# A change to a kernel

A Trainium2 kernel in Tile. Each change is traced through the code before it is run; then its result is given, and at the end why.

## The inputs

From the reference program:

~~~python
D_MODEL = 2048
BATCH = 1
SEQ = 256
DEPTH = 1
CHUNK = 64
Q_BLOCK = 128
EPS = 1e-6
ROPE_THETA = 10000.0
RET_HEADS = 8
RET_QK_DIM = 128
RET_V_DIM = 256
RET_QK_W = RET_HEADS * RET_QK_DIM
RET_V_W = RET_HEADS * RET_V_DIM
MLA_HEADS = 16
Q_LORA = 512
KV_LORA = 512
QK_NOPE = 128
QK_ROPE = 64
V_HEAD = 128
MLA_QK_DIM = QK_NOPE + QK_ROPE
MLA_V_W = MLA_HEADS * V_HEAD
D_FF = 4 * D_MODEL
IN_SPLITS = (RET_QK_W, RET_QK_W, RET_V_W, RET_V_W, Q_LORA, KV_LORA, QK_ROPE, D_MODEL, D_MODEL)
N_IN = sum(IN_SPLITS)
kernel_name = "hybrid_retention_mla_gated_encoder"
_drawn_inputs = setup_inputs
def setup_inputs(seed: int = 0) -> dict:
    key = jax.random.key(seed)
    ks = jax.random.split(key, 20)
    f32 = jnp.float32
    def nrm(k, shape, fan_in):
        return jax.random.normal(k, shape, f32) * (fan_in ** -0.5)
    def gain(k, shape):
        return 1.0 + 0.02 * jax.random.normal(k, shape, f32)
    x = jax.random.normal(ks[0], (BATCH, SEQ, D_MODEL), f32)
    start = jax.random.randint(ks[1], (BATCH, 1), 0, 4096, dtype=jnp.int32)
    positions = (start + jnp.arange(SEQ, dtype=jnp.int32)[None, :]).astype(jnp.int32)
    return {
        "x": x,
        "positions": positions,
        "norm_mix_g": gain(ks[2], (DEPTH, D_MODEL)),
        "w_in": nrm(ks[3], (DEPTH, D_MODEL, N_IN), D_MODEL),
        "ret_norm_g": gain(ks[4], (DEPTH, RET_V_W)),
        "w_ret_o": nrm(ks[5], (DEPTH, RET_V_W, D_MODEL), RET_V_W),
        "q_a_norm_g": gain(ks[6], (DEPTH, Q_LORA)),
        "w_q_b": nrm(ks[7], (DEPTH, Q_LORA, MLA_HEADS * MLA_QK_DIM), Q_LORA),
        "kv_a_norm_g": gain(ks[8], (DEPTH, KV_LORA)),
        "w_kv_b": nrm(ks[9], (DEPTH, KV_LORA, MLA_HEADS * (QK_NOPE + V_HEAD)), KV_LORA),
        "w_mla_o": nrm(ks[10], (DEPTH, MLA_V_W, D_MODEL), MLA_V_W),
        "w_out": nrm(ks[11], (DEPTH, D_MODEL, D_MODEL), D_MODEL),
        "norm_mlp_g": gain(ks[12], (DEPTH, D_MODEL)),
        "w_up": nrm(ks[13], (DEPTH, D_MODEL, D_FF), D_MODEL),
        "w_down": nrm(ks[14], (DEPTH, D_FF, D_MODEL), D_FF),
        "norm_f_g": gain(ks[15], (D_MODEL,)),
    }
def setup_inputs(seed=0):
    import zlib
    import numpy as np
    out = dict(_drawn_inputs(seed))
    spreads = {}
    factors = {'norm_mix_g': 3.887,
     'ret_norm_g': 22.912,
     'q_a_norm_g': 24.533,
     'kv_a_norm_g': 26.908,
     'norm_mlp_g': 12.366,
     'norm_f_g': 20.905}
    for name, (base, spread) in spreads.items():
        noise = np.random.default_rng([zlib.crc32(name.encode()), seed]).standard_normal(out[name].shape)
        drawn = base * np.exp(spread * noise) if base else spread * noise
        out[name] = __import__('jax').numpy.asarray(drawn.astype(out[name].dtype))
    for name, factor in factors.items():
        out[name] = (out[name] * factor).astype(out[name].dtype)
    return out
~~~

## The kernel

This version passes the check below. Parts that the changes do not touch are left out, as marked.

~~~python
import math
from contextlib import ExitStack
import numpy as np
import concourse.bass as bass
import concourse.bacc as bacc
import concourse.tile as tile
from concourse import mybir
from concourse._compat import with_exitstack
from concourse.bass_utils import run_bass_kernel_spmd
F32 = mybir.dt.float32
F32R = mybir.dt.float32r
BF16 = mybir.dt.bfloat16
# ... lines 13 to 15 left out
P = 128
S = 256
D = 2048
KT = D // P
LORA = 512
LT = LORA // P
RH = 8
MH = 16
CHUNK = 64
DFF = 8192
FT = DFF // P
SU = 4
SJ = KT // 2
ST = SU * 1024 // P
EARLY, LATE = 3, 2
AHEAD = 4
MAKE = 7
SUMS = (0, 1, 2, 5, 8, 11, 13, 15, 17), (0, 1, 2)
TURN = 2, 3, 5, 6
MIDST = 0, 1, 2, 3, 5, 6
MANUAL = {getattr(mybir.EngineType, n) for n in ('Activation', 'DVE', 'PE', 'SP', 'Pool')}
SSF = 68
DP = FT // 2
KP = KT // 2
XC = 2, 10
EARLIES = 7, 15, 60
# ... lines 42 to 47 stand in the diff
LOWEST = -3.4e38
WARM = 8
MASKED = -3.0e38
MAGIC = 12582912.0
INV_2PI = float(np.float32(1.0 / (2.0 * math.pi)))
C1 = 6.25
C2 = 17.0 / 512.0
C3 = float(np.float32(2.0 * math.pi - C1 - C2))
PI_F = 3.1415925
V_MIX, V_RET, V_QA, V_KV, V_MLP, V_INV = 0, 16, 32, 36, 40, 56
N_VEC = 60
FIRSTS = 6
LEAD = S + FIRSTS * P
C_ID, C_MASK = 0, 128
# ... lines 62 to 92 left out
def block_kernel(ctx: ExitStack, tc: tile.TileContext, A):
    nc = tc.nc
    V, SC, G, PE = nc.vector, nc.scalar, nc.gpsimd, nc.tensor
    act = ctx.enter_context(tc.tile_pool(name="act", bufs=6))
    wp = ctx.enter_context(tc.tile_pool(name="wp", bufs=3))
    cp = ctx.enter_context(tc.tile_pool(name="cp", bufs=1))
    pmm = ctx.enter_context(tc.tile_pool(name="pmm", bufs=4, space=bass.MemoryType.PSUM))
    pat = ctx.enter_context(tc.tile_pool(name="pat", bufs=4, space=bass.MemoryType.PSUM))
    def big(name, dt=F32, shape=(P, KT, S)):
        return act.tile(list(shape), dt, tag="act16", name=name)
    class Pair:
        def __init__(self, name):
            self.t = [big(f"{name}{i}", F32R, (P, KT // 2, 2, S)) for i in range(2)]
        def both(self, k):
            return self.t[k // 8][:, k % 8].rearrange("p j n -> p (j n)")
        def hi(self, k, sl=slice(None)):
            return self.t[k // 8][:, k % 8, 0, sl]
        def lo(self, k, sl=slice(None)):
            return self.t[k // 8][:, k % 8, 1, sl]
# ... lines 112 to 117 stand in the diff
        def both(self, k):
            return self.t[:, k].rearrange("p j n -> p (j n)")
        def hi(self, k, sl=slice(None)):
            return self.t[:, k, 0, sl]
        def lo(self, k, sl=slice(None)):
            return self.t[:, k, 1, sl]
    def mmps(name):
        return pmm.tile([P, 512], F32, tag="mm", name=name)
    def atps(name):
        return pat.tile([P, 512], F32, tag="at", name=name)
    uid = [0]
    def wtile(kind, shape):
        uid[0] += 1
        dt, bufs = (F32, 5) if kind == "raw" else (F32R, 4)
        return wp.tile(shape, dt, tag=kind, bufs=bufs, name=f"{kind}{uid[0]}")
    def weights(src, shape, into=None):
        raw = wtile("raw", shape)
        hi, lo = into or (wtile(kind, shape) for kind in ("hi", "lo"))
# ... lines 136 to 139 left out
        V.tensor_tensor(out=lo, in0=raw, in1=hi.bitcast(F32), op=ALU.subtract)
# ... lines 141 to 154 left out
        for half, w in enumerate(ws):
            t_pass1(out, w, x, half * HK, HK, half == 0)
        for half, w in enumerate(ws):
            t_pass2(out, w, x, half * HK, HK, half == 1)
    def lora_pair(src, x, spare=False):
        hi, lo = weights(src, [P, 2, LT, P])
# ... lines 161 to 167 left out
    def n_unit(outs, src, x, k0, nk, start, stop):
        for kh in range(0, nk, 2):
            w = weights(src[:, kh : kh + 2], [P, 2, 512])
            first, last = start and kh == 0, stop and kh == nk - 2
            for t, out in enumerate(outs):
                n_tile(out, w, x, t, k0 + kh, 2, first, last)
# ... lines 174 to 181 left out
    def combine(pair, j, o, pool=None):
# ... lines 183 to 189 left out
            x, q = wtile("raw", [P, n, 2, 2, P]), wtile("raw", [P, n, 4, P])
        hi, lo = pair.span(2 * j, 2 * n)
# ... lines 192 to 197 left out
        V.tensor_tensor(out=a2, in0=a11, in1=a12, op=ALU.subtract)
        V.tensor_tensor(out=a5, in0=a11, in1=a21, op=ALU.subtract)
        yield
        V.tensor_tensor(out=a6, in0=a2, in1=a21, op=ALU.subtract)
        V.tensor_tensor(out=a4, in0=a6, in1=a22, op=ALU.add)
        yield
        split(o[:, :, 0], o[:, :, 1], q)
    class Combos:
        FORM = {2: 0, 5: 1, 6: 2, 4: 3}
        RAW = {1: (1, 0), 3: (0, 1), 7: (1, 1)}
        def __init__(self, name, pair):
            self.name, self.pair, self.t = name, pair, []
        def make(self, c):
            if c == 0:
                self.t.append(zx.tile([P, KT // 4, 2, 4, P], F32R, name=f"{self.name}0"))
            elif c == 2:
                self.t.append(big(f"{self.name}1", F32R, (P, KT // 4, 2, 4, P)))
            return combine(self.pair, 2 * c, self.t[-1][:, c % 2 * 2 : c % 2 * 2 + 2])
        def get(self, f, j):
            if f in self.RAW:
                k, t = self.RAW[f]
                ts = slice(t * P, (t + 1) * P)
                return self.pair.hi(2 * j + k, ts), self.pair.lo(2 * j + k, ts)
            o = self.t[j // 4][:, j % 4]
            return o[:, 0, self.FORM[f]], o[:, 1, self.FORM[f]]
    slot = [0]
    env = {}
    def rings(pool, more, sraw, forms, big=None):
        slot[0] = -1
        env.update(pool=pool, more=more, sraw=sraw, forms=forms, big=big)
    def pair(shape):
# ... lines 229 to 231 left out
            return [wtile(kind, shape) for kind in ("hi", "lo")]
# ... lines 233 to 240 left out
    class Step:
        def __init__(self, qs, src, x, j, between, end):
            self.qs, self.src, self.x, self.j, self.between, self.end = qs, src, x, j, between, end
            self.ws = {}
        def load(self, part):
            if part:
                return
            self.rb = wtile("raw", [P, 2, 512])
# ... lines 249 to 251 left out
                self.ra = wtile("raw", [P, 2, 512])
            nc.sync.dma_start(self.ra, self.src[:, :2])
            nc.sync.dma_start(self.rb, self.src[:, 2:])
            forms = env["forms"]
# ... lines 256 to 271 left out
        def mm(self, part):
            if part == 0:
                self.between()
            if part == 0 and self.j == 0:
                self.qs.update({f: (mmps if f in (3, 4, 2, 5) else atps)(f"zs{uid[0]}{f}") for f in (3, 4, 2, 5, 6, 1, 7)})
            hi, lo = self.ws.pop(part)
            first, last = self.j == 0, self.j == SJ - 1
            for f, i, o in PRODUCTS:
                if i == part:
                    ah, al = self.x.get(f, self.j)
                    q = self.qs[f]
                    PE.matmul(q, ah, hi[:, o], start=first, stop=False)
                    PE.matmul(q, al, hi[:, o], start=False, stop=False)
                    PE.matmul(q, ah, lo[:, o], start=False, stop=last)
            if part == 3 and last:
                self.end()
    ROLE = {(0, 0): 0, (0, 1): 1, (1, 0): 4, (1, 1): 7}
    class Banks:
# ... lines 290 to 295 stand in the diff
        def add(self, f, a, w):
            if f not in self.q:
                self.q[f] = (mmps if (f in ROLE.values()) == (self.half == 0) else atps)(f"{self.name}{self.half}{f}")
                start = True
            else:
                start = False
            self.left[f] -= 1
            q, (ah, al), (wh, wl) = self.q[f], a, w
            PE.matmul(q, ah, wh, start=start, stop=False)
            PE.matmul(q, ah, wl, start=False, stop=False)
            PE.matmul(q, al, wh, start=False, stop=self.left[f] == 0)
    class Tokens:
        def __init__(self, pair, j, sets):
            self.pair, self.j, self.sets = pair, j, sets
        def load(self):
            pass
        mix = prep = cut = load
        def block(self, k, t):
            ts = slice(t * P, (t + 1) * P)
            return self.pair.hi(2 * self.j + k, ts), self.pair.lo(2 * self.j + k, ts)
        def get(self, f):
            if f in Combos.RAW:
                return self.block(*Combos.RAW[f])
            c = self.sets[:, self.j]
            return c[:, 0, Combos.FORM[f]], c[:, 1, Combos.FORM[f]]
    class Eight:
        def __init__(self, banks, src, h, into=None):
            self.banks, self.src, self.h, self.into, self.raw, self.ws = banks, src, h, into, {}, {}
# ... lines 324 to 326 left out
            self.raw[part] = wtile("raw", [P, 2, 512])
# ... lines 328 to 339 left out
        def add(self, part, t, c):
            hi, lo = self.ws[part]
            i = c if part else 1 - c
            self.banks.add(ROLE[t, c], self.h.block(part, t), (hi[:, i], lo[:, i]))
        def mm(self, part):
            for t in range(2):
                for c in range(2):
                    self.add(part, t, c)
            self.ws.pop(part)
            self.after(part)
        def after(self, part):
            pass
    class Seven(Step):
        def __init__(self, banks, src, h, n, end=None):
            super().__init__(None, src, None, n, None, end)
            self.banks, self.h = banks, h
# ... lines 356 to 366 left out
        def mm(self, part):
            hi, lo = self.ws.pop(part)
            for f, i, o in PRODUCTS:
                if i == part:
                    self.banks.add(f, self.h.get(f), (hi[:, o], lo[:, o]))
            if part == 3 and self.end:
                self.end()
    def partial(banks, tmp):
# ... lines 375 to 381 stand in the diff
        SC.copy(q5, q[5])
        tt(f, q[2], e, ALU.subtract)
        yield
        tt(e, e, q5, ALU.subtract)
        tt(q5, q5, f, ALU.add)
        yield
    later = []
    def soon(n):
        for entry in list(later):
            entry[0] -= 1
            if entry[0] < 0:
                later.remove(entry)
                entry[1]()
    def stream(parts, after, before=lambda n: None):
        loaded = prepped = 0
        for n, (it, h) in enumerate(parts):
            ahead = AHEAD if n else 2
            before(n)
            while loaded < min(len(parts), n + ahead + 3):
                parts[loaded][0].load(parts[loaded][1])
                loaded += 1
            while prepped < min(len(parts), n + ahead + 1):
                parts[prepped][0].prep(parts[prepped][1])
                prepped += 1
            it.mm(h)
            after(n)
            soon(n)
    def product(parts, name, src, x, sets, tmp, at, done, order):
        count = sum(isinstance(p, Seven) for p, h in parts if h == 0)
# ... lines 411 to 417 stand in the diff
                if part:
                    for t in range(2):
                        for c in range(2):
                            later.append([2 * t + c, lambda t=t, c=c: done(banks, t, c, 2 * half + c)])
            s = list(range(sets.shape[1]))[: len(at[half])]
            n = [j for j in order if j not in s]
            for m in range(KP):
                if m in at[half]:
                    j = s.pop(0)
                    st = Seven(banks, src[half, j], Tokens(x, j, sets), count, end if m == max(at[half]) else None)
                    parts += [(st, h) for h in range(4)]
                    count += 1
                else:
                    j = n.pop(0)
                    st = Eight(banks, src[half, j], Tokens(x, j, sets))
                    parts += [(st, h) for h in range(2)]
            st.after = last
        return parts
    def s_end(qs, out, tmp, last):
        t3, e, f, q5 = (tmp[:, i] for i in range(4))
# ... lines 438 to 472 left out
        V.tensor_tensor(out=out, in0=ps[:, :S], in1=t, op=ALU.add)
# ... lines 474 to 477 left out
    def split(hi, lo, val, scale=None):
        if scale is None:
            SC.copy(hi, val)
            V.tensor_tensor(out=lo, in0=val, in1=hi.bitcast(F32), op=ALU.subtract)
        else:
            SC.activation(hi, val, AF.Copy, scale=scale)
            V.scalar_tensor_tensor(
                lo, in0=val, scalar=scale, in1=hi.bitcast(F32), op0=ALU.mult, op1=ALU.subtract
            )
# ... lines 487 to 495 left out
    rope_pool = rctx.enter_context(tc.tile_pool(name="rope", bufs=2))
# ... lines 497 to 499 left out
    for _ in range(WARM):
# ... lines 501 to 505 left out
    ip = ictx.enter_context(tc.tile_pool(name="ip", bufs=1))
    def mm3(out, st, mv, start=True, stop=True):
        (sh, sl), (mh, ml) = st, mv
        PE.matmul(out, sh, mh, start=start, stop=False)
        PE.matmul(out, sh, ml, start=False, stop=False)
        PE.matmul(out, sl, mh, start=False, stop=stop)
# ... lines 512 to 518 left out
    ident = con[:, C_ID : C_ID + P]
# ... lines 520 to 523 left out
    vec = cp.tile([P, N_VEC], F32, name="vec")
# ... lines 525 to 546 left out
        G.tensor_tensor(out=out, in0=out, in1=negh[:, :width], op=ALU.pow)
    rx = cp.tile([P, 2], F32, name="rx")
    def row(k):
        t = lead0[:, N_VEC:] if k == 0 else wtile("raw", [P, LEAD])
# ... lines 551 to 556 left out
    def lead():
# ... lines 558 to 560 left out
        for k in range(KT):
            t = rows[k]
            split(x.hi(k), x.lo(k), t[:, :S], scale=vec0[:, V_MIX + k : V_MIX + k + 1])
            hi, lo = (wtile(kind, [P, FIRSTS * P]) for kind in ("hi", "lo"))
            step = 3 if k < 2 else FIRSTS
            for j in range(0, FIRSTS, step):
                cs = slice(j * P, (j + step) * P)
# ... lines 568 to 589 left out
        for _ in turning:
            pass
    early = ip.tile([P, FIRSTS, S], F32, name="early")
# ... lines 593 to 601 left out
        SC.activation(sin, ang, AF.Sin, scale=sgn)
        SC.activation(cos, kk, AF.Sin, scale=-1.0, bias=halfpi)
# ... lines 604 to 613 left out
        elif n in (2, 3):
# ... lines 615 to 621 left out
    def rope(out, ps, cos, sin, step):
        n = ps.shape[1]
        tmp = rope_pool.tile([P, n, S], F32, tag="rope", bufs=1, name="rope")
# ... lines 625 to 633 left out
        V.tensor_tensor(out=out, in0=ps, in1=cos.to_broadcast([P, n, S]), op=ALU.mult)
        V.tensor_tensor(out=out, in0=out, in1=tmp, op=ALU.add)
    qk = big("qk", shape=(P, 2, RH, S))
    class Turned:
        def __init__(self, u):
            self.u, self.raw, self.ws = u, {}, {}
        def load(self, part):
            self.raw[part] = wtile("raw", [P, HK, P])
# ... lines 642 to 646 left out
        def mm(self, part):
            if part == 0:
                self.ps = atps(f"qk{self.u}")
            w = self.ws.pop(part)
            t_pass1(self.ps, w, x, part * HK, HK, part == 0)
            t_pass2(self.ps, w, x, part * HK, HK, part == 1)
            if part:
                h, i = divmod(self.u, 2)
                if i == 0:
                    vals[h] = rope_pool.tile([P, 2, S], F32, tag="val", bufs=2, name=f"val{h}")
                join(vals[h][:, i], self.ps)
                if i:
                    later.append([1, lambda: rope(qk[:, :, h], vals.pop(h), *tabs[0], 64)])
    vals = {}
    rv = big("rv", shape=(P, 2, D))
    def tokens(out, act):
        def done(banks, t, c, col):
            o = out[:, t, col * 512 : (col + 1) * 512]
            V.tensor_tensor(out=o, in0=banks.q[ROLE[t, c]], in1=banks.rest[t, c], op=ALU.add)
            later.append([1, lambda: SC.activation(o, o, act, scale=rx[:, t : t + 1])])
        return done
    def run(parts, after=lambda n: None, before=lambda: None):
# ... lines 669 to 673 left out
    def room(name, more, sraw, big=None):
        ctx = ExitStack()
        pool = ctx.enter_context(tc.tile_pool(name=name, bufs=1))
        tmp = pool.tile([P, 4, 512], F32, name=f"{name}sums")
        rings(pool, more, sraw, pool.tile([P, 2, 2, 512], F32, name=f"{name}forms"), big)
        return ctx, pool, tmp
    spare = big("sparea", F32R, (P, 2, 2, 1024))
    sums = big("sumsa", shape=(P, 8, 512))
    tmp = sums[:, :4]
    rings(None, 2, False, sums[:, 4:].rearrange("p (a b) n -> p a b n", a=2), spare)
    parts = [(t, h) for t in map(Turned, range(FIRSTS, 2 * RH)) for h in range(2)]
    making = iter([])
    def after(n):
        nonlocal making
        settle(n)
        if n in XC:
            i = 2 * XC.index(n)
            making = combine(x, i, xc[:, i : min(i + 2, 3)], ip)
# ... lines 692 to 698 left out
    def n_cols(name, src, x, c, between=()):
        pss = [mmps(f"{name}{c}{t}") for t in range(2)]
        todo = iter(between)
        for kq in range(4):
            n_unit(pss, src[4 * c + kq], x, 4 * kq, 4, kq == 0, kq == 3)
            fn = next(todo, None)
            if fn:
                fn()
        return pss
    with tc.tile_pool(name="rp", bufs=1) as rp:
# ... lines 709 to 711 left out
        def ret_gates():
            for g in range(RH // 2):
                pss = [mmps(f"rg{g}{t}") for t in range(2)]
                for kq in range(4):
                    for kh in range(2):
                        src = A["w_rg"][4 * g + kq][:, 2 * kh : 2 * kh + 2]
# ... lines 718 to 733 left out
        def ret_scores(h):
            q, k = qk[:, 0, h], qk[:, 1, h]
            qs, ks, _ = preps[h]
# ... lines 737 to 745 left out
        def ret_values(h):
# ... lines 747 to 754 left out
            on = rp.tile([P, 2, S], F32, tag="on", bufs=3, name=f"on{h}")
            mv = rp.tile([P, 2, 2], F32, tag="mv", bufs=2, name=f"mv{h}")
            rs = rp.tile([P, 2], F32, tag="rs", bufs=2, name=f"rsd{h}")
            for t in range(2):
                st = rp.tile([P, 6], F32, tag="st", bufs=2, name=f"st{h}{t}")
# ... lines 760 to 773 left out
        def ret_out(h):
# ... lines 775 to 777 left out
            pT = atps(f"rt{h}")
# ... lines 779 to 799 left out
        m1 = big("m1", shape=(P, 2, D))
        ret_out(RH - 2)
        ret_out(RH - 1)
    kctx, kp, tmp = room("kb", 2, False, spare)
# ... lines 804 to 806 left out
        V.tensor_tensor(out=p, in0=banks.q[ROLE[t, c]], in1=p, op=ALU.add)
        V.tensor_tensor(out=o, in0=o, in1=p, op=ALU.mult)
    parts = product([], "gr", A["w_gret"], x, xc, tmp, SEVEN["gr"], tokens(m1, AF.Sigmoid), range(KP))
    making = iter([])
    def after(n):
        nonlocal making
        if n == 20:
            making = combine(ry, 0, yc[:, :2], kp)
        elif n == 32 and yc.shape[1] > 2:
            making = combine(ry, 2, yc[:, 2:], kp)
# ... lines 817 to 820 left out
    with ExitStack() as mctx:
# ... lines 822 to 887 left out
        gm = big("gm", shape=(P, 2, D))
        kctx, kp, tmp = room("kc", 2, False)
        turning = None
        def after(n):
# ... lines 892 to 901 left out
        my = Pair("my")
# ... lines 903 to 918 left out
        def mla_scores(h):
# ... lines 920 to 930 left out
            parts = (slice(0, P), slice(P, 384))
# ... lines 932 to 936 left out
            for j, sl in enumerate(parts):
                SC.activation(
                    pr[:, sl], pr[:, sl], AF.Exp, bias=mx[:, j : j + 1],
                    accum_out=mx[:, 2 + j : 3 + j],
# ... lines 941 to 945 left out
        def mla_turn(h):
            pr = probs[h]
            pT = atps(f"mt{h}")
            for b in range(3):
                PE.transpose(pT[:, b * P : (b + 1) * P], pr[:, b * P : (b + 1) * P], ident)
            pt = mp.tile([P, P], F32, tag="pt", bufs=2, name=f"pt{h}")
            SC.copy(pt, pT[:, S:384])
            pp = mp.tile([P, 2, S], F32R, tag="pp", bufs=2, name=f"pp{h}")
            split(pp[:, 0], pp[:, 1], pT[:, :S])
            probs[h] = pt, pp
        def mla_values(h):
            pt, pp = probs.pop(h)
            vs, v1 = heads[h // 4, "v"]
            if h % 2 == 0:
                outs[h // 2] = atps(f"my{h}")
            pm = outs[h // 2]
            o = (h % 2) * S
            es = slice(h % 4 * P, (h % 4 + 1) * P)
            mm3(pm[:, o : o + S], (vs[:, 0, es], vs[:, 1, es]), (pp[:, 0], pp[:, 1]))
            PE.matmul(pm[:, o + P : o + S], v1[:, es], pt, start=False, stop=True, skip_group_check=True)
            if h % 2 == 1:
# ... lines 967 to 973 stand in the diff
            raw = rope_pool.tile([P, 2, S], F32, tag="val", bufs=2, name=f"raw{g}")
            for i, ps in lora_pair(A["w_qpe"][g // 2, :, j0 : j0 + 2], cq, g == 0):
                join(raw[:, i], ps)
                if i:
                    pe = mp.tile([P, 2, S], F32, tag="pe", bufs=2, name=f"pe{g}")
                    rope(pe, raw, *tabs[1], 32)
                    pes = vkp[:, 5 + g % 2].rearrange("p (i j n) -> p i j n", i=2, j=2)
                    for j, b in enumerate(sides):
                        SC.copy(pes[b, :, j], pe[b, :, P:])
# ... lines 983 to 990 left out
                yield
            for jj in range(2):
                js = slice(2 * jj, 2 * jj + 2)
                qh = []
                for i, ps in lora_pair(A["w_qn"][g, :, js], cq, g == jj == 0):
# ... lines 996 to 999 left out
                    split(qs[:, 0], qs[:, 1], q0[:, P:])
                    qh.append((q0[:, :P], qs))
                    yield
                for i, ps in lora_pair(A["w_kn"][g, :, js], ckv, g == jj == 0):
                    h = 4 * g + 2 * jj + i
# ... lines 1005 to 1007 left out
                    split(ks[:, 0], ks[:, 1], k0)
                    heads[h] = (*qh[i], k0[:, :P], ks)
                    yield
            pss = [mmps(f"v{g}{t}") for t in range(2)]
            for kh in range(2):
                n_unit(pss, A["w_v"][g, :, 2 * kh : 2 * kh + 2], ckv, 2 * kh, 2, kh == 0, kh == 1)
                yield
            vs = vkp[:, 2 * (g % 2) : 2 * (g % 2) + 2]
            split(vs[:, 0], vs[:, 1], pss[0])
            v1 = mp.tile([P, 512], F32, tag="v1", bufs=2, name=f"v1{g}")
# ... lines 1018 to 1024 stand in the diff
                mo[c] = [mmps(f"mo{c}{t}") for t in range(2)]
            for kps in (range(4), range(4, 6)):
                for c in range(2):
                    for kp in kps:
                        mo_part(c, kp)
                        yield
        SLOTS = (
# ... lines 1032 to 1034 left out
        def mla_attention(g):
            plan = {}
            slots = SLOTS[g == 3]
            for fn, when in zip((mla_scores, mla_turn, mla_values), slots):
                for i in range(4):
                    plan.setdefault(when[i], []).append((fn, 4 * g + i))
            for slot in range(max(plan) + 1):
                for fn, h in plan.get(slot, ()):
                    fn(h)
                yield
        def interleave(a, b):
            for _ in a:
                next(b, None)
            for _ in b:
                pass
# ... lines 1050 to 1120 stand in the diff
    def square(pair, ps):
        t = zp.tile([P, 2, S], F32, tag="hs", bufs=5, name=f"hs{pair}")
        SC.activation(t, ps.rearrange("p (j n) -> p j n", j=2), AF.Relu)
        store(pair, 0, t)
    class Unit:
        def __init__(self, i, order, between=None):
            self.i, self.order, self.between, self.raw, self.ws = i, order, between, {}, {}
        def load(self, part):
            self.raw[part] = wtile("raw", [P, HK, P])
            nc.sync.dma_start(self.raw[part], A["w_up"][self.i][:, part * HK : (part + 1) * HK])
        def prep(self, part):
            hi, lo = pair([P, HK, P])
            split(hi, lo, self.raw.pop(part))
            self.ws[part] = hi, lo
        def mm(self, part):
            if part == 0:
                self.ps = atps(f"z{self.i}")
            w = self.ws.pop(part)
            t_pass1(self.ps, w, hT, part * HK, HK, part == 0)
            t_pass2(self.ps, w, hT, part * HK, HK, part == 1)
            if part:
                self.evict()
            if self.between:
                self.between(part)
        def evict(self):
            pair, n = divmod(ST + self.i, 2)
            t = zp.tile([P, 2, S], F32, tag="hs", bufs=5, name=f"hs{pair}{n}")
            SC.copy(t, self.ps.rearrange("p (j n) -> p j n", j=2))
            def rest():
                SC.activation(t[:, :1], t[:, :1], AF.Relu)
                store(pair, n, t[:, :1])
# ... lines 1152 to 1154 left out
    def turn(u, jj):
        pT = atps(f"zt{u}{jj}")
        for j in range(2):
            kt = 2 * jj + j
            for t in range(2):
                o = j * S + t * P
                src = zo[:, 0, 2 * t + kt // 4, kt % 4 * P : kt % 4 * P + P]
                PE.transpose(pT[:, o : o + P], src, ident)
        square(4 * u + jj, pT)
    def step(u, j, qs):
        def end():
            sums = s_end(qs, zo[:, 0].rearrange("p (t c) n -> p t c n", t=2), zo[:, 1], u == SU - 1)
            next(sums)
            later.extend([d, lambda: next(sums)] for d in SUMS[u == SU - 1])
            turns.extend(lambda jj=jj: turn(u, jj) for jj in range(4))
        def between():
            if turns and j in TURN:
                turns.pop(0)()
        return Step(qs, A["w_up_s"][u, j], hc, j, between, end)
    def drain(n):
        def fn(part):
# ... lines 1176 to 1183 stand in the diff
        qs = {}
        for j in range(SJ):
            st = step(u, j, qs)
            for h in range(4):
                parts.append((st, h))
                if (u, j, h) in use:
                    un = Unit(units.pop(0), 0)
                    parts += [(un, 0), (un, 1)]
    assert not units
    for n, i in enumerate(range(FT - ST - LATE, FT - ST)):
        un = Unit(i, 0, drain(((0, 1), (1, 2))[n]))
        parts += [(un, 0), (un, 1)]
    reach = len(parts)
    combs, sets = {}, {}
    ssf = cp.tile([P, 2, SSF], F32, name="ssf")
    rf = cp.tile([P, 2], F32, name="rf")
    class Hidden:
        def __init__(self, j):
            self.j = j
# ... lines 1203 to 1228 left out
        def get(self, f):
            if f in Combos.RAW:
                return self.block(*Combos.RAW[f])
            i = {5: 0, 2: 1, 6: 2, 4: 3}[f]
            c = sets[self.j]
            return c[:, 0, i], c[:, 1, i]
    class Kept(Eight):
        def mm(self, part):
            pass
# ... lines 1238 to 1242 left out
        V.scalar_tensor_tensor(h, in0=p, scalar=rh2[:, t : t + 1], in1=h, op0=ALU.mult, op1=ALU.add)
    def finish(half, t, c, n, lo=0, hi=512):
        h = residual(half, t, c)[:, lo:hi]
        ps = both[half].q[ROLE[t, c]][:, lo:hi]
        V.scalar_tensor_tensor(h, in0=ps, scalar=rh2[:, t : t + 1], in1=h, op0=ALU.mult, op1=ALU.add)
        def square():
            SC.activation(ps, h, AF.Square, accum_out=ssf[:, t, n : n + 1])
        return square
    def scale(t, c):
        h = residual(0, t, c)
        V.tensor_tensor(out=h, in0=h, in1=gt[:, 0, c * 512 : (c + 1) * 512], op=ALU.mult)
# ... lines 1254 to 1258 left out
    def sums(t, n):
        r = rf[:, t : t + 1]
        if n == 2:
            V.reduce_sum(r, ssf[:, t, :3], axis=mybir.AxisListType.X)
            V.tensor_scalar(r, r, 1.0 / D, EPS, op0=ALU.mult, op1=ALU.add)
            return
        V.scalar_tensor_tensor(r, in0=ssf[:, t, n : n + 1], scalar=1.0 / D, in1=r, op0=ALU.mult, op1=ALU.add)
        if n == 4:
            G.tensor_tensor(out=r, in0=r, in1=negh[:, :1], op=ALU.pow)
    def normalize(t, lo, hi):
        r = rf[:, t : t + 1]
        o = hn2[:, t, lo:hi]
        if lo < 1024:
            SC.activation(o, o, AF.Copy, scale=r)
        else:
            V.scalar_tensor_tensor(o, in0=o, scalar=r, in1=gt[:, 0, lo:hi], op0=ALU.mult, op1=ALU.mult)
        nc.sync.dma_start(A["out"][t * P : (t + 1) * P, lo:hi], o)
    both = [Banks("dn", half, DP, len(at)) for half, at in enumerate(DS)]
    order = [*range(ST // 2, DP), *range(ST // 2)]
    orders = order, placed(order, DS[0], DS[1])
    hooks, kept, count = {}, [], 0
# ... lines 1280 to 1286 stand in the diff
            later.extend([2 * d + 1, lambda: next(sums)] for d in range(2))
            later.extend([2 * d + 5, lambda d=d: spread(d)] for d in range(2))
        for m, j in enumerate(orders[half]):
            if m == 1:
                hooks[len(parts)] = half
            if m in at:
                st = Seven(banks, A["w_down"][half, j], Hidden(j), count, end if m == max(at) else None)
                parts += [(st, h) for h in range(4)]
                count += 1
            elif half and m >= DP - KEPT:
                kept.append(Kept(banks, A["w_down"][half, j], Hidden(j), m != DP - 2))
                parts += [(kept[-1], h) for h in range(2)]
# ... lines 1299 to 1316 stand in the diff
            gt = big("gt", shape=(P, 2, D))
            G.dma_start(gt[:, 0], A["norm_f_g"].partition_broadcast(P))
        elif hooks.get(n) == 1:
            for t in range(2):
                for c in range(2):
                    def one(t=t, c=c):
                        later.append([1, finish(0, t, c, c)])
                    later.append([2 * t + c, one])
# ... lines 1325 to 1333 stand in the diff
    with tc.manual_schedule(engines=MANUAL):
        stream(parts, after, before)
        assert not later
        for t in range(2):
            for c in range(2):
                for d in kept:
                    for part in range(2):
                        d.add(part, t, c)
                if c == 0:
                    finish(1, t, 0, 2)()
# ... lines 1344 to 1347 left out
                    sums(t, 2)
                else:
                    halves = [finish(1, t, 1, 3, 0, 256)]
# ... lines 1351 to 1355 left out
        for lo, hi in ((1024, 1280), (0, 256), (1280, 2048), (256, 1024)):
# ... lines 1357 to 1360 left out
def _n_units(w):
    k, n = w.shape
    u = w.reshape(k // 512, 4, P, n // 512, 512).transpose(3, 0, 2, 1, 4)
    return np.ascontiguousarray(u.reshape(-1, P, 4, 512))
def _s_steps(w):
    k, n = w.shape
    b = w.reshape(k // 256, 2, P, n // 1024, 2, 512)
    q = np.stack([b[:, 0, :, :, 1], b[:, 1, :, :, 0], b[:, 1, :, :, 1], b[:, 0, :, :, 0]], axis=3)
    return np.ascontiguousarray(q.transpose(2, 0, 1, 3, 4))
def _cols(v):
    return np.asarray(v).reshape(-1, P).T
def kernel(x, positions, norm_mix_g, w_in, ret_norm_g, w_ret_o, q_a_norm_g, w_q_b,
# ... lines 1373 to 1386 left out
    ins = {
        "x": x2,
        "lead": np.ascontiguousarray(np.concatenate(vecs + [lead.reshape(P, -1)], axis=1)),
        "positions": np.ascontiguousarray(np.asarray(positions).reshape(S)),
# ... lines 1391 to 1393 left out
        "w_rv": _s_steps(s_rv),
        "w_rg": _n_units(s_rg),
        "w_gret": _s_steps(s_gret),
        "w_ret_o": _s_steps(np.asarray(w_ret_o)[0]),
        "w_cq": np.ascontiguousarray(s_cq.reshape(8, 2, P, 512).transpose(0, 2, 1, 3)),
        "w_ckv": np.ascontiguousarray(
            np.concatenate([s_ckv, s_kpe], axis=1).reshape(8, 2, P, 2, 288).transpose(0, 3, 2, 1, 4)
        ),
        "w_gmla": _s_steps(s_gmla),
        "w_qpe": four(qb[:, :, 128:]),
# ... lines 1404 to 1411 stand in the diff
        "norm_f_g": np.ascontiguousarray(np.asarray(norm_f_g).reshape(D)),
    }
    nc = bacc.Bacc("TRN2", target_bir_lowering=False, num_devices=1, dynamic_dma_scratch_size=2048)
    A = {
        n: nc.dram_tensor(n, a.shape, mybir.dt.from_np(a.dtype), kind="ExternalInput").ap()
        for n, a in ins.items()
    }
    A["out"] = nc.dram_tensor("out", (S, D), F32, kind="ExternalOutput").ap()
    with tile.TileContext(nc, schedule_with_timeline_sim=True) as tc:
        block_kernel(tc, A)
    res = run_bass_kernel_spmd(nc, [ins], core_ids=[0])
    return np.asarray(res.results[0]["out"]).reshape(1, S, D)
~~~

## The check

Each version is built for the chip and then run in the instruction-level simulator with its race detector on. The run must end, and the outputs must be finite and agree with the reference within bounds. A version can fail by a data race, a semaphore race, a deadlock, NaN or inf, wrong values, a read of memory that it has not written, or a refusal by the build. The simulator fills memory that was never written with NaN and refuses most reads of bytes that still belong to an earlier tile. Tile gives a tile its slot at its first write; tiles of one tag take their slots in the order in which the code first writes them, while other ready work may be reordered; a deadlock over slots is found when the kernel is built. The race detector takes semaphore waits and drains, with what follows from them, as order. Queue order serves between TensorE's matmuls and transposes, except in the row-tile case below; on another engine it does not order a compute instruction's write after an earlier compute instruction's read, whatever the distance. It also counts as data races, when nothing orders them, two engines on one PSUM bank and 32-partition quadrant, reads included; two matmuls from different row tiles of one tiling mode into one bank and quadrant; and two Pool instructions in which different Q7 cores both read or both write the same 16 partitions, the cores being counted from each operand's start partition. A wait on an engine's compute instruction covers its earlier compute instructions. Most reads of SBUF or PSUM bytes last written under another tensor's name are refused, padding included.

## Change 1, to the kernel above

~~~diff
--- before.py
+++ after.py
@@ -42,6 +42,7 @@
 SEVEN = {"rv": ((2, 4, 5), (2, 4, 5)), "gr": ((3, 5), (2, 4, 5)), "yr": ((2, 4, 5), (2, 4, 5)), "gm": ((3, 5, 6), (2, 4, 5))}
 DS = (4, 7, 9, 12, 14, 17, 19, 22, 24, 27), (3, 5, 7, 9, 11, 13, 15, 17, 19, 21, 24, 27)
 KEPT = 3
+OUTS = (3, 6), (4, 6), ()
 MORE = 3
 EPS = 1e-6
 QK_SCALE = float(192.0 ** -0.5)
@@ -112,6 +113,11 @@
         def span(self, k, n):
             b = self.t[k // 8][:, k % 8 : k % 8 + n]
             return b[:, :, 0], b[:, :, 1]
+    class Grown(Pair):
+        def __init__(self, name):
+            self.name, self.t = name, []
+        def grow(self):
+            self.t.append(big(f"{self.name}{len(self.t)}", F32R, (P, KT // 2, 2, S)))
     class Lora:
         def __init__(self, t):
             self.t = t
@@ -290,6 +296,7 @@
         def __init__(self, name, half, pairs, steps):
             self.name, self.half, self.q = name, half, {}
             self.left = {f: steps for f in range(1, 8)}
+            self.rest = {}
             self.left[0] = 0
             for f in ROLE.values():
                 self.left[f] += 2 * (pairs - steps)
@@ -375,7 +382,7 @@
         q = banks.q
         def tt(o, a, b, op):
             V.tensor_tensor(out=o, in0=a, in1=b, op=op)
-        t3, e, f, q5 = (tmp[:, i] for i in range(4))
+        t3, e, f, q5 = tmp
         banks.rest = {(0, 0): q5, (0, 1): e, (1, 0): f, (1, 1): t3}
         SC.copy(t3, q[3])
         tt(e, q[6], t3, ALU.add)
@@ -411,7 +418,7 @@
         for half in range(2):
             banks = Banks(name, half, KP, len(at[half]))
             def end(banks=banks, half=half):
-                sums = partial(banks, tmp)
+                sums = partial(banks, [tmp[:, i] for i in range(4)])
                 late = max(at[half]) > KP - 3
                 later.extend([d if late else 2 * d + 1, lambda: next(sums)] for d in range(2))
             def last(part, banks=banks, half=half):
@@ -967,7 +974,7 @@
                 pv = outs.pop(h // 2).rearrange("p (j n) -> p j n", j=2)
                 split(*my.span(h - 1, 2), pv)
         cq, ckv = Lora(cc[:, :LT]), Lora(cc[:, LT:])
-        mg = Pair("mg")
+        mg = Grown("mg")
         mo = {}
         def mla_projections(g):
             j0 = 2 * (g % 2)
@@ -1018,7 +1025,7 @@
             SC.copy(v1, pss[1])
             heads[g, "v"] = vs, v1
         def mo_part(c, kp):
-            src = A["w_mla_o"][4 * c + kp // 2][:, kp % 2 * 2 : kp % 2 * 2 + 2]
+            src = A["w_mo"][4 * c + kp // 2][:, kp % 2 * 2 : kp % 2 * 2 + 2]
             n_unit(mo[c], src, my, 2 * kp, 2, kp == 0, kp == 7)
         def mla_out_begin():
             for c in range(2):
@@ -1050,71 +1057,46 @@
         for g in range(4):
             interleave(mla_projections(g), mla_attention(g - 1) if g else iter(()))
         interleave(mla_out_begin(), mla_attention(3))
-        def merge(c):
+        mys = big("mys", F32R, (P, 4, 2, 4, P))
+        for i in range(0, len(OUTS[0]), 2):
+            for _ in combine(my, i, mys[:, i : i + 2]):
+                pass
+        for c in range(2):
             cs = slice(c * 512, (c + 1) * 512)
+            for kp in (6, 7):
+                mo_part(c, kp)
             for t, ps in enumerate(mo[c]):
                 V.tensor_tensor(out=gm[:, t, cs], in0=ps, in1=gm[:, t, cs], op=ALU.mult)
                 V.tensor_tensor(out=gm[:, t, cs], in0=gm[:, t, cs], in1=m1[:, t, cs], op=ALU.add)
-        def merge_turn(c):
-            for jj in range(2):
-                pT = atps(f"mt{c}{jj}")
-                for j in range(2):
-                    for t in range(2):
-                        o = j * S + t * P
-                        k = 4 * c + 2 * jj + j
-                        PE.transpose(pT[:, o : o + P], gm[:, t, k * P : (k + 1) * P], ident)
-                split(*mg.span(4 * c + 2 * jj, 2), pT.rearrange("p (j n) -> p j n", j=2))
-        for c in range(2):
-            for kp in (6, 7):
-                mo_part(c, kp)
-            merge(c)
-        for c in range(2, 4):
-            mo[c] = n_cols("mo", A["w_mla_o"], my, c, [None, lambda: merge_turn(c - 2), lambda: merge_turn(c - 1)][: c])
-            merge(c)
-        for c in (2, 3):
-            merge_turn(c)
+        mg.grow()
     rctx.close()
-    hn = big("hn", shape=(P, 2, D))
-    nc.sync.dma_start(hn, A["x"].rearrange("(t p) d -> p t d", p=P))
-    hT = Pair("hT")
-    def mlp_turn(c):
-        for jj in range(2):
-            pT = atps(f"ht{c}{jj}")
-            for j in range(2):
-                kt = 4 * c + 2 * jj + j
-                for t in range(2):
-                    o = j * S + t * P
-                    PE.transpose(pT[:, o : o + P], hn[:, t, kt * P : (kt + 1) * P], ident)
-            for j in range(2):
-                kt = 4 * c + 2 * jj + j
-                g = vec[:, V_MLP + kt : V_MLP + kt + 1]
-                split(hT.hi(kt), hT.lo(kt), pT[:, j * S : (j + 1) * S], scale=g)
+    hT = Grown("hT")
+    def turned(name, c, jj, src):
+        pT = mmps(f"{name}{c}{jj}")
+        for j in range(2):
+            kt = 4 * c + 2 * jj + j
+            for t in range(2):
+                o = j * S + t * P
+                PE.transpose(pT[:, o : o + P], src[:, t, kt * P : (kt + 1) * P], ident)
+        return pT
+    def merge_turn(c, jj):
+        pT = turned("mt", c, jj, gm)
+        split(*mg.span(4 * c + 2 * jj, 2), pT.rearrange("p (j n) -> p j n", j=2))
+    def mlp_turn(c, jj):
+        pT = turned("ht", c, jj, hn)
+        for j in range(2):
+            kt = 4 * c + 2 * jj + j
+            g = vec[:, V_MLP + kt : V_MLP + kt + 1]
+            split(hT.hi(kt), hT.lo(kt), pT[:, j * S : (j + 1) * S], scale=g)
     zp = ctx.enter_context(tc.tile_pool(name="zp", bufs=1))
     hidd = ctx.enter_context(tc.tile_pool(name="hidd", bufs=1, space=bass.MemoryType.DRAM))
     zctx = ExitStack()
     zx = zctx.enter_context(tc.tile_pool(name="zx", bufs=1))
+    small = zx.tile([P, 2, 2, 512], F32, name="small")
     hc = Combos("hc", hT)
     ssh = cp.tile([P, 2, 4], F32, name="ssh")
     rh2 = cp.tile([P, 2], F32, name="rh2")
-    for c in range(4):
-        cs = slice(c * 512, (c + 1) * 512)
-        pss = [mmps(f"wo{c}{t}") for t in range(2)]
-        for kq in range(4):
-            n_unit(pss, A["w_out"][4 * c + kq], mg, 4 * kq, 4, kq == 0, kq == 3)
-            if kq == 0 and c:
-                mlp_turn(c - 1)
-        if c:
-            for _ in hc.make(c - 1):
-                pass
-        for t in range(2):
-            V.tensor_tensor(out=hn[:, t, cs], in0=pss[t], in1=hn[:, t, cs], op=ALU.add)
-            SC.activation(pss[t], hn[:, t, cs], AF.Square, accum_out=ssh[:, t, c : c + 1])
-    for t in range(2):
-        V.reduce_sum(rh2[:, t : t + 1], ssh[:, t], axis=mybir.AxisListType.X)
-    V.tensor_scalar(rh2, rh2, 1.0 / D, EPS, op0=ALU.mult, op1=ALU.add)
-    V.reciprocal(rh2, rh2)
     hid = [hidd.tile([P, 2, S], F32, name=f"hid{i}") for i in range(FT // 2)]
-    forms = big("forms", shape=(P, 4, 2, 512))
     def store(pair, n, t):
         SC.activation(t, t, AF.Square)
         G.dma_start(hid[pair][:, n : n + t.shape[1]], t)
@@ -1176,8 +1158,126 @@
             for _ in range(n[part]):
                 turns.pop(0)()
         return fn
+    class Box:
+        t = None
+        def __getitem__(self, k):
+            return self.t[k]
+    mgs = Box()
+    hn = None
+    def hs(name):
+        return zp.tile([P, 2, S], F32, tag="hs", bufs=5, name=name).rearrange("p j n -> p (j n)")
+    def total(banks, t, c):
+        p = banks.q[ROLE[t, c]]
+        if banks.rest:
+            V.tensor_tensor(out=banks.rest[t, c], in0=p, in1=banks.rest[t, c], op=ALU.add)
+            return banks.rest[t, c]
+        return p
+    def merged(banks, t, c):
+        o = (2 + c) * 512
+        cs = slice(o, o + 512)
+        V.tensor_tensor(out=gm[:, t, cs], in0=total(banks, t, c), in1=gm[:, t, cs], op=ALU.mult)
+        V.tensor_tensor(out=gm[:, t, cs], in0=gm[:, t, cs], in1=m1[:, t, cs], op=ALU.add)
+    def added(banks, t, c):
+        col = 2 * banks.half + c
+        p, o = total(banks, t, c), hn[:, t, col * 512 : (col + 1) * 512]
+        V.tensor_tensor(out=o, in0=p, in1=o, op=ALU.add)
+        SC.activation(p, o, AF.Square, accum_out=ssh[:, t, col : col + 1])
+    class Held(Eight):
+        def mm(self, part):
+            self.plan[part]()
+    def outputs(name, half, src, x, sets, at, done, then, held=False):
+        banks = Banks(name, half, KP, len(at))
+        out, pair_of = [], iter([j for j in range(KP) if j >= len(at)])
+        def end():
+            sums = partial(banks, [hs(f"{name}{half}s{i}") for i in range(4)])
+            later.extend([2 * d + 1, lambda: next(sums)] for d in range(2))
+        def last(part):
+            if part:
+                for c in range(2):
+                    for t in range(2):
+                        later.append([2 * c + t, lambda t=t, c=c: done(banks, t, c)])
+                    for jj in range(2):
+                        later.append([3 * c + 3 + jj, lambda c=c, jj=jj: then(c, jj)])
+        for m in range(KP):
+            if m in at:
+                j = at.index(m)
+                st = Seven(banks, src[j], Tokens(x, j, sets), j, end if m == max(at) else None)
+                out += [(st, h) for h in range(4)]
+            else:
+                j = next(pair_of)
+                st = (Held if held and m > KP - 3 else Eight)(banks, src[j], Tokens(x, j, sets))
+                out += [(st, h) for h in range(2)]
+        if held:
+            a, b = out[-4][0], out[-2][0]
+            def column(it, c):
+                for part in range(2):
+                    for t in range(2):
+                        it.add(part, t, c)
+            def finish(it, c):
+                column(it, c)
+                for t in range(2):
+                    done(banks, t, c)
+            a.plan = (lambda: column(a, 0)), (lambda: finish(b, 0))
+            b.plan = (lambda: column(a, 1)), (lambda: finish(b, 1))
+        else:
+            st.after = last
+        return out
+    acts, steps = {}, []
+    def act_at(n, fn):
+        acts.setdefault(n, []).append(fn)
+    def grown_turn(pair, turn):
+        def fn(c, jj):
+            if jj == 0 and len(pair.t) < (c + 2) // 2:
+                pair.grow()
+            turn(c, jj)
+        return fn
+    def second(c, jj):
+        if c == jj == 0:
+            mg.grow()
+        merge_turn(2 + c, jj)
+    def third(c, jj):
+        if c == jj == 0:
+            hT.grow()
+        mlp_turn(c, jj)
+    parts = outputs("mo", 1, A["w_mo1"][0], my, mys, OUTS[0], merged, second)
+    o1 = len(parts)
+    parts += outputs("wo", 0, A["w_out"][0], mg, mgs, OUTS[1], added, third)
+    o2 = len(parts)
+    parts += outputs("wo", 1, A["w_out"][1], mg, mgs, OUTS[2], added, None, True)
+    z0 = len(parts)
+    def combos():
+        mgs.t = big("mgs", F32R, (P, 4, 2, 4, P))
+        for i in range(0, len(OUTS[1]), 2):
+            yield from combine(mg, i, mgs.t[:, i : i + 2])
+            yield
+    def load_residual():
+        nonlocal hn
+        hn = big("hn", shape=(P, 2, D))
+        G.dma_start(hn, A["x"].rearrange("(t p) d -> p t d", p=P))
+    for i in range(4):
+        act_at(1 + i, lambda i=i: merge_turn(i // 2, i % 2))
+    act_at(o1 - 3, lambda: steps.append(combos()))
+    act_at(o1, load_residual)
+    act_at(o2 + 8, lambda: steps.append(hc.make(0)))
+    act_at(o2 + 12, lambda: steps.append(hc.make(1)))
+    def late_turns():
+        hT.grow()
+        for jj in range(2):
+            mlp_turn(2, jj)
+    act_at(z0 - 2, late_turns)
+    def last_turns():
+        for jj in range(2):
+            mlp_turn(3, jj)
+        steps.append(hc.make(2))
+    act_at(z0, last_turns)
+    def spread():
+        for t in range(2):
+            V.reduce_sum(rh2[:, t : t + 1], ssh[:, t], axis=mybir.AxisListType.X)
+        V.tensor_scalar(rh2, rh2, 1.0 / D, EPS, op0=ALU.mult, op1=ALU.add)
+        V.reciprocal(rh2, rh2)
+    act_at(z0 + 4, spread)
     early = [Unit(i, 0) for i in range(EARLY)]
-    parts = [(e, h) for h in range(2) for e in early]
+    parts += [(e, h) for h in range(2) for e in early]
     units = list(range(EARLY, FT - ST - LATE))
     use = {(u, j, 1) for u in range(SU) for j in MIDST} | {(u, SJ - 1, 3) for u in range(SU - 1)}
     for u in range(SU):
@@ -1280,7 +1380,7 @@
     for half, banks in enumerate(both):
         at = DS[half]
         def end(banks=banks):
-            sums = partial(banks, gt[:, 1].rearrange("p (i n) -> p i n", i=4))
+            sums = partial(banks, [gt[:, 1, i * 512 : (i + 1) * 512] for i in range(4)])
             def spread(t):
                 for c in range(2):
                     fold(banks.half, t, c, banks.rest[t, c])
@@ -1299,18 +1399,19 @@
             else:
                 d = Eight(banks, A["w_down"][half, j], Hidden(j))
                 parts += [(d, h) for h in range(2)]
-    making = iter(())
     def after(n):
-        nonlocal making, zo, keep, hn2, gt
-        if n == 0:
-            mlp_turn(3)
+        nonlocal zo, keep, hn2, gt
+        for fn in acts.get(n, ()):
+            fn()
+        if n == z0:
             keep = hidd.tile([P, 2, D], F32, name="hnkeep")
             SC.dma_start(keep, hn)
             zo = big("zo", shape=(P, 2, 4, 512))
-        elif n == MAKE:
-            making = hc.make(3)
-        if n < 2 * EARLY or n % 2 == 0:
-            next(making, None)
+        elif n == z0 + MAKE:
+            steps.append(hc.make(3))
+        if steps and (n < z0 + 2 * EARLY or n % 2 == 0):
+            if next(steps[0], steps) is steps:
+                steps.pop(0)
         if hooks.get(n) == 0:
             hn2 = big("hn2", shape=(P, 2, D))
             G.dma_start(hn2, keep)
@@ -1325,9 +1426,11 @@
                     later.append([6 + 2 * t + c, lambda t=t, c=c: scale(t, c)])
     hp = None
     zo = keep = hn2 = gt = None
-    rings(zp, MORE, True, forms)
+    rings(zp, MORE, True, small)
     def before(n):
         nonlocal hp
+        if n == z0 + 1:
+            env["forms"] = big("forms", shape=(P, 4, 2, 512))
         if hp is None and n + AHEAD + 3 >= reach:
             zctx.close()
             hp = ctx.enter_context(tc.tile_pool(name="hp", bufs=1))
@@ -1404,8 +1507,9 @@
         "w_qn": four(qb[:, :, :128]),
         "w_kn": four(kvb[:, :, :128]),
         "w_v": _n_units(np.ascontiguousarray(kvb[:, :, 128:]).reshape(LORA, D)),
-        "w_mla_o": _n_units(np.asarray(w_mla_o)[0]),
-        "w_out": _n_units(np.asarray(w_out)[0]),
+        "w_mo": _n_units(np.asarray(w_mla_o)[0][:, :1024]),
+        "w_mo1": _s_steps(np.asarray(w_mla_o)[0][:, 1024:]),
+        "w_out": _s_steps(np.asarray(w_out)[0]),
         "w_up_s": _s_steps(np.asarray(w_up)[0][:, : SU * 1024]),
         "w_up": _t_units(np.asarray(w_up)[0][:, SU * 1024 :]),
         "w_down": _s_steps(np.asarray(w_down)[0]),
~~~

### Trace

1. Hunks, in order.
 - `OUTS = (3, 6), (4, 6), ()`: positions of the seven-product steps for three new products.
 - `Grown`: a Pair whose 16 KiB "act16" tiles are created on demand.
 - `self.rest = {}` in `Banks`; `partial` takes a list of four tiles, and `product` passes slices.
 - `mg = Grown("mg")`; `mo_part` reads `w_mo`.
 - The old merge, merge_turn, mlp_turn and w_out loops go. `mys` and its combine come in, and columns 0 and 1 are merged in place.
 - `turned` takes its PSUM tile from `mmps` (tag "mm", 4 slots); both turns formerly used `atps`. `small` joins zx; `forms` moves.
 - `outputs`, `Held`, `acts`, `steps`: three products ("mo" half 1, "wo" half 0, "wo" half 1) lead the manual stream.
 - `end` of the down product passes slices of `gt`; `after` and `before` are offset by z0; the host weights are re-laid.

2. Host shapes. `_s_steps` of a [2048, 2048] weight gives (2, 8, 128, 4, 512), so `A["w_out"][0][j]` is [128, 4, 512]. `w_mo1` is (1, 8, ...) and is indexed `[0]`. `_n_units` of 1024 columns gives 8 units, and `4 * c + kp // 2` with c in 0..1 reaches at most 7. These close.

3. Trip numbers. "mo": m = 0..2 are Eights (n 0 to 5), m = 3 a Seven (6 to 9), m = 4, 5 Eights (10 to 13), m = 6 a Seven (14 to 17), m = 7 an Eight (18, 19). So o1 = 20. "wo" 0: m = 0..3 at 20 to 27, Seven m = 4 at 28 to 31, m = 5 at 32, 33, Seven m = 6 at 34 to 37, m = 7 at 38, 39. So o2 = 40. "wo" 1 has eight Eights, so z0 = 56.

4. Slots of act16 (6). At the start gm, m1, my0, my1, mys, mg0 are live: 6. mgs, hn and mg1 replace mys, my0 and my1 once "mo" has read them; hT0 and hT1 replace m1 and gm; hc1, zo and forms replace mg0, mg1 and mgs. At z0 + 2: hn, hT0, hT1, hc1, zo, forms, again 6. The count of these tiles closes.

5. Does each mg block exist before its matmul? `merge_turn(i // 2, i % 2)` at n = 1..4 writes blocks 0 to 7. `last` fires at n = 19 and queues `[3 * c + 3 + jj, ... then(c, jj)]`. `soon` decrements in the same trip and fires below 0, so `second(0, 0)` runs at n = 22, `second(0, 1)` at 23, `second(1, 0)` at 25 and `second(1, 1)` at 26. "wo" 0 reads j = 4 (blocks 8, 9) at n = 24 and j = 5 at n = 26. In code order each write precedes its read.

6. PSUM slots of "mo" (half 1). `(mmps if (f in ROLE.values()) == (self.half == 0) else atps)`: ROLE values are 0, 1, 4, 7, so for half 1 these four are in `atps` and 2, 3, 5, 6 in `mmps`. The turns at n = 1..4 use `mmps`, and products 2, 3, 5, 6 first appear at n = 6 or later. The earlier `mo[c]` tiles were read by the merges. No clash here.

7. Release of "mo"'s mm tiles. `end` runs at n = 17 and queues delays 1 and 3. The first `next(sums)` fires at n = 18 and reads q[3], q[6], q[5] and q[2], all before the first yield. The four "mm" slots can therefore be free by n = 20.

8. PSUM slots of "wo" 0 (half 0). At n = 20 the first Eight adds the four pairs (t, c), which are f = 0, 1, 4, 7. For half 0 the test gives True == True, so all four are `mmps`. With `bufs=4` the tag "mm" is now full. These tiles stay open until `added` reads them through `total`; `added` is queued by `last` at n = 39.

9. Question: where do the turns of n = 22 to 26 find a bank? `second` calls `merge_turn(2 + c, jj)`, which calls `turned`, and that begins `pT = mmps(f"{name}{c}{jj}")`. It needs a fifth "mm" slot while the four are held. The holders release only after the final matmuls of "wo" 0 and `added`. Those matmuls include j = 4 at n = 24, whose stationary operands are `self.pair.hi(2 * self.j + k, ts)`, blocks 8 and 9 of mg. They are written by `split(*mg.span(4 * c + 2 * jj, 2), pT...)`, that is, from the tile that cannot get its slot. The cycle is: pT waits for a "wo" 0 bank, the bank waits for the matmuls of j = 4..7, and those wait for the split of pT.

10. Could another order escape it? The transposes could run before the "wo" 0 tiles only by being first written earlier, but tiles of one tag are first written in code order, and PE is in `MANUAL`. The code writes four "wo" tiles at n = 20 and the turn at n = 22. No read of a "wo" tile lies between. The cycle is met on every schedule, and slot deadlocks are found at the build.

11. The later turns. `third` fires at n = 42 onward, during "wo" 1 (half 1), whose roles sit in `atps`; `total` reads "wo" 0's banks at 39 to 42, so "mm" slots come free. `late_turns` and `last_turns` also find "mm" free. Only the second merge turns clash.

12. Timing of the sums. `later.extend([2 * d + 1, lambda: next(sums)] for d in range(2))` fires at n = 18 and n = 20 for "mo". `done(0, 0)` has delay 0 at n = 19, so it fires at 19. It reads `banks.rest[0, 0]`, which is q5, and overwrites it with p + q5. Only at n = 20 do `tt(e, e, q5, ALU.subtract)` and `tt(q5, q5, f, ALU.add)` run. `product` uses delay d where `max(at[half]) > KP - 3`, and here max is 6 > 5. So the merged block (0, 0) lacks f, and (0, 1) subtracts a q5 that already holds p. "wo" 0 repeats it at n = 38 to 40. This is a second fault, of wrong values, but it needs a run.

13. `Held` plans. At z0 - 4, `column(a, 0)` uses both parts of a; preparation has reached z0, so they exist. At z0 - 2, a0, a1, b0, b1 and the three following pairs make 7. The ring's exact length is in lines left out (229 to 240), so this is not decided further. `small` adds 8 KiB in zx; the total cannot be formed from the printed lines.

14. Weighing. The values fault of step 12 is certain in a run, but the slot cycle of step 9 comes first, at the build, and holds on every order the rules allow. The forecast is that the build finds a deadlock over the "mm" PSUM slots at the merge turn for block 8 during "wo" 0.

Verdict before the run: it deadlocks (chance of passing: 3 in 100).

### Result

The version deadlocked.

~~~text
DeadlockException: Deadlock detected!
Tile mt20_7534 (needed by I-7535, InstMatmult from kernel.py::1080) is waiting for a slot of tag 'mm' of pool 'pmm' (bufs=4); all of that tag's slots are held by wo00_7467, wo01_7471, wo04_7475, wo07_7479.
Tile raw832_7700 (needed by I-7701, InstDMACopy from kernel.py::335) is waiting for a slot of tag 'raw' of pool 'wp' (bufs=5); all of that tag's slots are held by raw817_7492, raw818_7513, raw823_7609, raw826_7634, raw829_7652.
If the tiles on a line above must be live at the same time, raise bufs= for their tag or give some of them another tag.
  line 1524, in kernel: with tile.TileContext(nc, schedule_with_timeline_sim=True) as tc:
~~~

## Trying a fix

Steps 8 to 10 found the cycle: `mt20` is the n = 22 turn, and `wo00`, `wo01`, `wo04`, `wo07` fill 'mm'. That turn needs the 'at' slots "mo" frees and "wo" 0 takes only at n = 28. Step 12's late second `next(sums)` must also precede `done`.

~~~diff
--- before.py
+++ after.py
@@ -1072,6 +1072,6 @@
     rctx.close()
     hT = Grown("hT")
-    def turned(name, c, jj, src):
-        pT = mmps(f"{name}{c}{jj}")
+    def turned(name, c, jj, src, bank=mmps):
+        pT = bank(f"{name}{c}{jj}")
         for j in range(2):
             kt = 4 * c + 2 * jj + j
@@ -1080,6 +1080,6 @@
                 PE.transpose(pT[:, o : o + P], src[:, t, kt * P : (kt + 1) * P], ident)
         return pT
-    def merge_turn(c, jj):
-        pT = turned("mt", c, jj, gm)
+    def merge_turn(c, jj, bank=mmps):
+        pT = turned("mt", c, jj, gm, bank)
         split(*mg.span(4 * c + 2 * jj, 2), pT.rearrange("p (j n) -> p j n", j=2))
     def mlp_turn(c, jj):
@@ -1191,5 +1191,5 @@
         def end():
             sums = partial(banks, [hs(f"{name}{half}s{i}") for i in range(4)])
-            later.extend([2 * d + 1, lambda: next(sums)] for d in range(2))
+            later.extend([d, lambda: next(sums)] for d in range(2))
         def last(part):
             if part:
@@ -1235,5 +1235,5 @@
         if c == jj == 0:
             mg.grow()
-        merge_turn(2 + c, jj)
+        merge_turn(2 + c, jj, atps)
     def third(c, jj):
         if c == jj == 0:
~~~

At n = 22 three of "mo"'s four 'at' tiles have been read, so each second turn finds a slot, and the splits free them before n = 28. The first turns keep 'mm'. Both sums now run at n = 17 and 18, and 37 and 38, ahead of `done` at 19 and 39. A remaining risk is the ring length for `Held`, where seven pairs may be live at n = 54. It weighs moderately. Chance of passing: 77 in 100.

The patched version passed the check.

The pass confirms that the 'mm' cycle is gone and that ring and space suffice, on the checker, as the patched version was not run on a chip. The bank hunks cure the deadlock and keep all three products in the stream. They give up only the second turns' 'mm' tiles. The delay hunk ran with them and was not tested alone.

## Why change 1 failed

Tile gives tiles of one tag their slots in the order in which the code first writes them, so a tile that open accumulators need as their operand's source must not wait for their slots. Before the change every turn took its tile from `atps` while the output products summed in `mmps`, which kept the two apart.

The second fault's rule: a queued reader of a `banks.rest` tile has to come after every `next(sums)` that still changes that tile and, where it overwrites the tile as `total` does, after every one that still reads it.

On a chip. The build stops while the instructions are being ordered, so no program exists and nothing reaches a chip.

The trace in hindsight. Steps 8 to 10 decided it and hold.

Step 12's second fault recounts correctly: sums at n = 18 and 20, `done(0, 0)` at 19. The build stopped before it could show, and no run held it alone. The patched version lacks it, with the sums at n = 17 and 18.

Step 13 rested on left-out lines and decided nothing. The first result left the ring length open; the patched version's pass shows that it and the space suffice.

To carry over. When a product is moved into a stream that fills its operand while running, count the slots of each PSUM tag held by the open accumulators, and check that the turn producing a later operand block still finds a slot of its own tag that they do not hold.
